# A change to a kernel

A Trainium2 kernel in Tile. Each change is traced through the code before it is run; then its result is given, and at the end why.

## The inputs

From the reference program:

~~~python
D_MODEL = 1024
BATCH = 1
SEQ = 512
DEPTH = 1
N_MEM = 256
D_MIX = D_MODEL
HEAD_DIM = 64
RET_WIDTH = D_MIX // 2
RWKV_WIDTH = D_MIX - RET_WIDTH
RET_HEADS = RET_WIDTH // HEAD_DIM
RWKV_HEADS = RWKV_WIDTH // HEAD_DIM
RET_CHUNK = 128
ROPE_BASE = 10000.0
DECAY_LORA = 64
AAA_LORA = 64
GATE_LORA = 160
RET_PROJ = 4 * RET_WIDTH
RWKV_PROJ = 3 * RWKV_WIDTH + DECAY_LORA + AAA_LORA + GATE_LORA
D_IN_PROJ = RET_PROJ + RWKV_PROJ
XATTN_HEADS = 4
XATTN_HEAD_DIM = D_MODEL // XATTN_HEADS
D_FF = 4 * D_MODEL
RMS_EPS = 1e-6
GN_EPS_RET = 1e-5
GN_EPS_RWKV = 64e-5
N_MIXERS = 4
N_HEADS_TOTAL = D_MODEL // HEAD_DIM
HPM = N_HEADS_TOTAL // N_MIXERS
GW = HPM * HEAD_DIM
MIX_WIDTH = GW * N_MIXERS
DIFF_QK_DIM = HEAD_DIM // 2
D_FF_2 = 2816
CONV_WIDTH = 3
NUM_BUCKETS = 32
MAX_EXACT = NUM_BUCKETS // 2
MAX_DISTANCE = 128
N_BIAS_HEADS = 2 * HPM
Q_BLOCK = 128
CMP_LEN = 32
CMP_STRIDE = 16
SEL_LEN = 64
N_SEL = 16
WINDOW = 512
FORCED_SCORE = 1.0e4
NEG = -1.0e30
EPS = 1e-6
def setup_inputs(seed=0):
    out = dict(first_inputs(seed))
    for name, value in second_inputs(seed + 1).items():
        if name != "x":
            out[name + "_2"] = value
    return out
def setup_inputs(seed=0):
    import zlib
    import numpy as np
    out = dict(_drawn_inputs(seed))
    spreads = {}
    factors = {'ret_gn_w': 2.909,
     'ret_gn_b': 6.914,
     'rwkv_w_up': 8.0,
     'rwkv_a0': 3.73,
     'rwkv_a_up': 3.728,
     'rwkv_k_k': 3.344,
     'rwkv_k_a': 2.977,
     'rwkv_gn_w': 3.242,
     'rwkv_gn_b': 8.0,
     'norm_xattn': 8.0,
     'norm_mem': 7.541,
     'norm_mix_g_2': 8.0,
     'norm_ffn_g_2': 8.0,
     'diff_qnorm_g_2': 8.0,
     'diff_knorm_g_2': 8.0,
     'diff_lambda_2': 24.256,
     'diff_subln_g_2': 41.865,
     'fox_qnorm_g_2': 8.0,
     'fox_knorm_g_2': 8.0,
     'fox_b_f_2': 36.571,
     'nsa_qnorm_g_2': 8.0,
     'nsa_knorm_g_2': 8.0,
     'ffn_conv_b_2': 23.691,
     'nsa_pe_2': 3.518}
    for name, (base, spread) in spreads.items():
        noise = np.random.default_rng([zlib.crc32(name.encode()), seed]).standard_normal(out[name].shape)
        drawn = base * np.exp(spread * noise) if base else spread * noise
        out[name] = __import__('jax').numpy.asarray(drawn.astype(out[name].dtype))
    for name, factor in factors.items():
        out[name] = (out[name] * factor).astype(out[name].dtype)
    return out
~~~

## The kernel

This version passes the check below. Parts that the changes do not touch are left out, as marked.

~~~python
import itertools
import math
from contextlib import ExitStack
import numpy as np
import concourse.bass as bass
import concourse.tile as tile
from concourse import mybir
F32 = mybir.dt.float32
F32R = mybir.dt.float32r
I32 = mybir.dt.int32
AF = mybir.ActivationFunctionType
OP = mybir.AluOpType
# ... lines 13 to 15 left out
S = 512
D = 1024
NT = 4
KT = 8
MEM = 256
FF = 4096
FF2 = 2816
EPS = 1e-6
# ... lines 24 to 31 stand in the diff
ADB = 2
ADQ = "scalar"
HOLD = (("mm", "mm", "mm", "ax"), ("ax", "ax"))
# ... lines 35 to 40 left out
BP = (0, 1, 2, 3)
# ... lines 42 to 60 left out
def _tables(x):
    f = np.float32
    sh = SH_PERM
    half = np.arange(128) // 64
# ... lines 65 to 70 left out
    t0["bones"] = (half[:, None] == half[None]).astype(f)
# ... lines 72 to 137 left out
def _chunk(w, cols, rows=None):
# ... lines 139 to 144 left out
    def add(w, cols, rows=None):
# ... lines 146 to 206 left out
def _pack(d):
    off, parts, o = {}, [], 0
    for n, a in d.items():
        a = np.ascontiguousarray(a)
        off[n] = (o, a.shape[1])
# ... lines 212 to 217 stand in the diff
        pool = lambda n, **k: ctx.enter_context(tc.tile_pool(name=n, **k))
        self.cst = pool("cst", bufs=1)
        self.wp = pool("wp", bufs=2)
        self.dr = pool("dr", bufs=1, space=DRAM)
        self.c = self.p = {}
        self.nc.scalar.preload_act_table_set(SILU)
        self.bias = {}
# ... lines 225 to 230 stand in the diff
        self.nc.scalar.dma_start(t, self.a[f"tab{i}"])
        for name, (o, w) in off.items():
            name = name[:-2] if name.endswith("_2") else name
            self.c[name] = t[:, o:o + w]
    def const(self, v, n=1):
        if v not in self.bias:
            t = self.cst.tile([128, 1], F32, name=f"b{len(self.bias)}")
            self.nc.gpsimd.memset(t, v)
            self.bias[v] = t
        return self.bias[v]
    def psum(self, **bufs):
        self.pbufs = bufs
        return self.tc.tile_pool(name="ps", bufs=1, space=PSUM, reuse_waits="tile")
    def bank(self, tag):
        return self.ps.tile([128, 512], F32, tag=tag, bufs=self.pbufs[tag], name=tag)
# ... lines 246 to 249 left out
    def act(self, out, in_, func=AF.Copy, **k):
        want = SETS.get(func)
        if want is None:
            return self.nc.scalar.activation(out=out, in_=in_, func=func, **k)
        if self.aset not in want:
            self.aset = want[0]
            load = self.nc.scalar.preload_act_table_set(self.aset).ins
            for x in self.aseg:
                self.after(load, x)
            self.aload, self.aseg = load, []
        i = self.nc.scalar.activation(out=out, in_=in_, func=func, **k)
        self.after(i.ins, self.aload)
        self.aseg.append(i.ins)
        return i
    def after(self, ins, first):
        dep = mybir.DependencyInfo(mybir.DependencyClass.NoSync, mybir.DependencyReason.DATA)
# ... lines 266 to 274 stand in the diff
    def mm(self, out, lhsT, rhs, start, stop, **k):
        return self.nc.tensor.matmul(out, lhsT, rhs, start=start, stop=stop, **k)
    def tr(self, out, in_):
        n = in_.shape[0]
        return self.nc.tensor.transpose(out, in_, self.c["ident"][:n, :n])
    def split(self, hi, lo, src):
        self.act(hi, src)
        self.tt(lo, src, hi.bitcast(F32), OP.subtract)
    def half(self, src, n, i):
        t = self.wp.tile([128, 1024], F32, tag="wraw", bufs=2, name="wraw")[:, :n]
        return t, src[:, i * n:(i + 1) * n]
    def halves(self, src):
        out = []
        for i in range(2):
            t, s = self.half(src, src.shape[1] // 2, i)
            self.nc.sync.dma_start(t, s)
            out.append(t)
        return out
    def fetch(self, nk, ncol, between=None):
        nc = self.nc
        n = nk * ncol
        src = self.a["weights"][self.woff:self.woff + 128 * n].rearrange("(p c) -> p c", p=128)
        self.woff += 128 * n
        hi, lo = [self.wp.tile([128, 2048], F32R, tag=t, name=t)[:, :n] for t in ("whi", "wlo")]
        for i in range(2):
            r, s = self.half(src, n // 2, i)
            for z in range(2 if between else 1):
                m = n // 4 if between else n // 2
# ... lines 303 to 309 stand in the diff
        return nk, ncol, v(hi), v(lo)
    def chunk(self):
        while len(self.wready) < 2 and self.plan:
            self.wready.append(self.fetch(*self.plan.pop(0)))
# ... lines 314 to 318 left out
    def gemm_t(self, acts, evac, n=512, base=0, kmajor=False, ks=None, sh=None, tag="mm", mid=None):
        nk, ncol, hi, lo = self.chunk()
        ah, al = acts
        if ks is not None:
            ah, al = (lambda k: acts[0](ks[k])), (lambda k: acts[1](ks[k]))
        cols = [slice(m * 128, m * 128 + 128) for m in range(ncol // 128)]
        if kmajor:
            bias = [()] * len(cols)
            if sh is not None:
                pool, s2 = sh
                pb = self.axps()[0:2, :ncol]
                for k in range(nk):
                    self.mm(pb, s2[:, k], hi[:, k], k == 0, False)
                    self.mm(pb, s2[:, k], lo[:, k], False, k == nk - 1)
# ... lines 333 to 335 left out
                for m, c in enumerate(cols):
# ... lines 337 to 341 left out
                bias = [(b[:, w + m:w + m + 1],) for m in range(len(cols))]
            tags = [tag] * len(cols) if isinstance(tag, str) else tag
            ps = [self.bank(z)[:, :n] for z in tags]
            for k in range(nk):
                if mid and k == mid[0]:
                    mid[1]()
                for c, o in zip(cols, ps):
                    self.mm3(o, hi[:, k, c], lo[:, k, c], ah(k), al(k), k == 0, k == nk - 1)
            self.flush()
            def drain(fn=evac):
# ... lines 352 to 355 left out
        else:
            drain = None
# ... lines 358 to 364 left out
        if not evac:
            return drain
        if kmajor:
            return drain()
        rest(evac, 0)
    def gemm_n(self, acts, evac, nt=NT, kmajor=False, tag="mm"):
        nk, ncol, hi, lo = self.chunk()
        ah, al = acts
        tok = lambda t: slice(128 * t, 128 * t + 128)
        if kmajor:
# ... lines 375 to 378 left out
            def drain(fn=evac):
                for t, o in enumerate(ps):
                    fn(t, 1, o.unsqueeze(1))
            return drain() if evac else drain
# ... lines 383 to 398 left out
        self.act(y, ms, AF.Ln, bias=self.const(eps))
        self.act(y, y, AF.Exp, scale=-0.5)
# ... lines 401 to 408 left out
    def first_norm(self, GA, p1, pr, xp):
# ... lines 410 to 420 left out
        drain = [self.gemm_n(self.acts_of(raw), None, kmajor=i == 0) for i in range(2)]
# ... lines 422 to 446 left out
        return self.acts_of(raw), tabs, scaled, rc, finish, drain
# ... lines 448 to 493 left out
    def ret_half(self, u, acts, rt, tabs, rc=None, finish=None, drain=None):
# ... lines 495 to 500 left out
        def rope(dst, scale):
            def evac(t0, n, ps):
# ... lines 503 to 508 left out
                for z in range(2):
                    sn = sins[:, t, z].unsqueeze(2).broadcast_to([128, n, 4, 32])
                    src = ps.rearrange("p i (h z e) -> p i h z e", z=2, e=32)[:, :, :, 1 - z]
# ... lines 512 to 527 left out
        if drain:
            drain[0](rope(qN, None))
            drain[1](rope(kN, gk))
# ... lines 531 to 616 left out
    def rwkv(self, acts, GA, p1, pers, rw):
# ... lines 618 to 620 left out
        lo, gl = self.rwkv_lora(acts)
# ... lines 622 to 710 left out
        self.act(Pt, sgw, AF.Exp, scale=-KAPPA, bias=self.const(OFFS))
        Q = sgw[:, :, 1:]
        ch = lambda t: t.rearrange("p (c i) -> p c i", i=64)
        self.act(Q, Q, AF.Exp, scale=KAPPA, bias=self.const(-OFFS))
# ... lines 715 to 717 left out
        self.act(sq, k, AF.Square, scale=p["k_k"][:, col])
# ... lines 719 to 722 left out
        self.act(rn, rn, AF.Ln, scale=2.0 ** 30)
        self.act(rn, rn, AF.Exp, scale=-0.5, bias=self.const(15.0 * math.log(2.0)))
# ... lines 725 to 748 left out
        to = self.pers.tile([128, 8, 32], F32, name=f"to{j}")
# ... lines 750 to 808 left out
    def rwkv_b(self, j):
# ... lines 810 to 812 left out
        src = self.tsc[j].rearrange("u b s t -> (u b) (s t)")
# ... lines 814 to 820 left out
        for s in range(31):
# ... lines 822 to 824 left out
            eng = nc.gpsimd if j in BP else nc.vector
# ... lines 826 to 829 left out
        dst = self.nsc[j].rearrange("u b (c q) t -> q (u b) c t", q=4)
# ... lines 831 to 834 left out
        W, bN, h2, pc, to = st["R"], st["bN"], st["h2"], st["pc"], st["to"]
# ... lines 836 to 925 left out
    def mem_kv(self, GA):
# ... lines 927 to 947 left out
        hh, hl, fh, fl = t[:, 0], t[:, 1], f[:, 0], f[:, 1]
# ... lines 949 to 972 left out
        return tuple(pool.tile([128, KT, S], F32R, tag=tag + z, name=tag + z) for z in "hl")
    def sumsq(self, pool, acc, k, src, scale=None, tag="sq", eng=None):
# ... lines 975 to 982 left out
        self.act(hi, src, AF.Copy, scale=scale)
        self.stt(lo, src, scale, hi.bitcast(F32), OP.mult, OP.subtract)
    def out_proj(self, GB, xp, y, o, X, drain):
# ... lines 986 to 992 left out
        for d in drain:
            d(ev)
        return h, acc
    def xattn(self, GA, GB, GC, xp, qp, X, h, acc):
        nc, c = self.nc, self.c
        kv = tuple(GC.tile([128, 4096], F32R, tag="GC" + z, name="GC" + z) for z in "hl")
        def reload(i):
            for z, raw in enumerate(self.halves(self.kvs[:, 2048 * i:2048 * i + 2048])):
                g = slice(2048 * i + 1024 * z, 2048 * i + 1024 * z + 1024)
                self.split(kv[0][:, g], kv[1][:, g], raw)
# ... lines 1003 to 1006 left out
        def scales():
# ... lines 1008 to 1011 left out
            half = xp.tile([128, NT], F32, name="qhalf")
# ... lines 1013 to 1023 left out
        def scores(hd, q):
            P = qp.tile([128, NT, MEM], F32, tag="xP", bufs=XPB, name="xP")
            for g in range(2):
# ... lines 1027 to 1035 left out
                sm = xp.tile([128, 2], F32, tag="xsm", bufs=2, name="xsm")
# ... lines 1037 to 1082 left out
    def mlp(self, GA, GB, GC, xp, mp, X, h, acc, p2):
# ... lines 1084 to 1087 left out
        s1 = xp.tile([128, S], F32, tag="acc", bufs=2, name="s1")
        s2 = xp.tile([128, S], F32, tag="acc2", name="s2")
# ... lines 1090 to 1119 left out
    def ada_step(self, ap, g, k):
# ... lines 1121 to 1123 left out
        src = self.a["ada"][2048 * 128 * (8 * g + k):2048 * 128 * (8 * g + k + 1)].rearrange("(p c) -> p c", p=128)
# ... lines 1125 to 1153 left out
    def shift_pair(self, pool, i):
        v = pool.tile([128, KT, 2], F32R, name=f"sh{i}")
        m = self.mods(i)
        self.act(v[:, :, 0], m)
        self.tt(v[:, :, 1], m, v[:, :, 0].bitcast(F32), OP.subtract)
        return v
    def second_norm(self, op, s1, s2):
        self.stt(s2, s1, EPS, s2, OP.mult, OP.add)
        q2 = self.axps()
        self.mm(q2, self.c["omean"], s2, True, True)
        return self.nrsqrt(op, q2, EPS * EPS, "comb")
    def final_scale(self, op, s1):
        q1 = self.axps()
        self.mm(q1, self.c["omean"], s1, True, True)
        return self.nrsqrt(op, q1, EPS, "rf"), self.halved(op, self.p["norm_final"], "gfin")
    def adaptive(self, h, X, A, r, sh, tmp):
        for k in range(KT):
            t = tmp[:, k]
            a, s = A[:, k:k + 1], sh[:, k:k + 1]
            self.stt(t, X[:, k], a, r, OP.mult, OP.mult)
            self.act(h[0][:, k], t, AF.Identity, bias=s)
            self.stt(h[1][:, k], t, s, h[0][:, k].bitcast(F32), OP.add, OP.subtract)
# ... lines 1176 to 1178 left out
        ps = self.axps()
# ... lines 1180 to 1184 left out
    def bias_view(self, t, x0, n, step=1):
        return t[:, 511 - x0::-step][:, :n]
    def bias_tile(self, t, h):
# ... lines 1188 to 1194 stand in the diff
        self.act(x, ps)
        self.act(sq, ps, AF.Square)
        def finish():
            ss = self.axps()
            self.mm(ss, c["bmean"] if d == 64 else c["bmean32"], sq, True, True)
# ... lines 1200 to 1205 stand in the diff
            finish()
    def flush(self):
        todo, self.pending = self.pending, []
        for f in todo:
            f()
    def soft_rows(self, pool, maps, fac, own=False):
        nc = self.nc
        nm = len(maps)
# ... lines 1214 to 1222 stand in the diff
                    nc.gpsimd.memset(e[:, n:], 0.0)
                e = e[:, :n]
            elif own:
                e = bias
            else:
                e = pool.tile([128, 512], F32, tag="E", bufs=self.nE, name="E")[:, :n]
            nc.vector.tensor_tensor_reduce(out=e, in0=ps, in1=bias, scale=1.0, scalar=-3.0e38,
                                           op0=OP.add, op1=OP.max, accum_out=mx[:, z:z + 1])
            E.append(e)
        self.ts(mx[:, :nm], mx[:, :nm], -1.0)
        for z in range(nm):
            self.act(E[z], E[z], AF.Exp, bias=mx[:, z:z + 1], accum_out=sm[:, z:z + 1])
        nc.vector.reciprocal(sm[:, :nm], sm[:, :nm])
        for f in fac:
            f(sm)
        return E, sm
    def weighted(self, pool, po, i, items):
        nc = self.nc
        PT = []
        for z, (P, row, v) in enumerate(items):
# ... lines 1243 to 1256 left out
            PT.append(t)
        blk = slice(128 * i, 128 * i + 128)
# ... lines 1259 to 1262 left out
        for z in range(0, len(items), 2):
            grp = list(range(z, min(z + 2, len(items))))
            for j in range(i + 1):
                for y in grp:
# ... lines 1267 to 1272 left out
                    o = po[64 * h:64 * h + 64, blk]
                    if v is None:
# ... lines 1275 to 1281 stand in the diff
        lam_init = 0.8 - 0.6 * math.exp(0.0)
        g = {}
        for z, (n, f) in enumerate((("dq", -0.5 * 32.0 ** -0.5), ("dk", -0.5), ("fq", -0.5 * 0.125), ("fk", -0.5),
                                    ("nq", -0.5 * 0.125), ("nkc", -0.5), ("nsw", -0.5),
# ... lines 1286 to 1299 stand in the diff
                    def early(m, ps, b):
                        self.tt(ts[m], ps, comb, OP.mult)
                        self.ts(ts[m], ts[m], b, scale, OP.add, OP.mult)
                    return drain(early)
                self.gemm_t(acts, ev, kmajor=kmajor, tag="pt" if kmajor else "mm")
            return ts, run
        def v_chunk():
            v = []
            def run():
                v.append(ap.tile([128, NT, 256], F32, tag="v", bufs=2, name="v"))
                self.gemm_n(acts, lambda t, n, ps: self.act(v[0][:, t:t + n], ps))
            return v, run
        def rows(hh, z=None):
            return slice(64 * hh, 64 * hh + 64) if z is None else slice(64 * hh + 32 * z, 64 * hh + 32 * z + 32)
# ... lines 1314 to 1327 stand in the diff
                    x = qa.tile([128, S], F32, tag="qkx", bufs=2, name="qkx")
                    self.act(x, ps)
                    nc.gpsimd.memset(kcx[:, :, :, 31:32], 0.0)
                    for z in range(2):
                        for e in range(2):
                            v = x[rows(z), e:]
                            src = bass.AP(v.tensor, v.offset, [list(v.ap[0]), [2, 16], [16, 31]])
# ... lines 1335 to 1345 stand in the diff
        def rest_chunk():
            dv.append(ap.tile([128, NT, 256], F32, tag="v", bufs=2, name="v"))
            halves = [self.chunk() for _ in range(2)]
            for t in range(NT):
                ps = self.mmps()[:, :400]
                for k in range(KT):
                    _, _, hi, lo = halves[k // 4]
                    tok = slice(128 * t, 128 * t + 128)
                    self.mm3(ps, acts[0](k)[:, tok], acts[1](k)[:, tok], hi[:, k % 4], lo[:, k % 4], k == 0, k == KT - 1)
# ... lines 1355 to 1357 left out
            self.act(gate, rest[:, :, 128:140], AF.Exp, scale=-1.0)
            self.ts(gate, gate, 1.0, None, OP.add)
            nc.vector.reciprocal(gate, gate)
        def bias_set(h0):
            ts = []
            for hd in range(4):
                t = ap.tile([128, 512], F32, tag="bt", bufs=4, name="bt")
                self.bias_tile(t, h0 + hd)
                ts.append(t)
# ... lines 1367 to 1371 left out
        nc.vector.tensor_reduce(lam[:, 0:2], lt, axis=AX.X, op=OP.add)
        self.act(lam[:, 0:2], lam[:, 0:2], AF.Exp)
        self.tt(lam[:, 2:3], lam[:, 1:2], lam[:, 0:1], OP.subtract)
        self.ts(lam[:, 3:4], lam[:, 2:3], lam_init, None, OP.subtract)
# ... lines 1376 to 1378 left out
        kc2 = ap.tile([128, 32], F32, name="kc2")
        vc = ap.tile([32, 64], F32, name="vc")
        self.vc = vc
        def phi_run():
            pc = self.axps()
            for z in range(2):
                for l in range(16):
                    f = 1024 * z + 64 * l
                    self.mm(pc[rows(z), 0:32], phi[:, f:f + 64], kcx[:, z, l], l == 0, l == 15)
# ... lines 1388 to 1394 left out
            for z in range(2):
                self.stt(kc2[rows(z)], kcv[0:64], g["nkc"][0:64], r[0:64], OP.mult, OP.mult)
# ... lines 1397 to 1403 stand in the diff
            for m in range(2):
                st = {}
# ... lines 1406 to 1421 stand in the diff
                                                  sm[:, 0:6].rearrange("p (b h) -> p b h", b=3), gv, OP.mult)]
                        if i == 0:
# ... lines 1424 to 1430 stand in the diff
                            st["po"] = self.bank("po")
                        E = st.pop(i)
                        full = lambda e: bass.AP(e.tensor, e.offset, [list(e.ap[0]), [1, 32]])
                        items = [(full(E[0]), 0, None), (full(E[1]), 1, None),
                                 (E[2], 0, vs), (E[3], 1, vs), (E[4], 0, vw), (E[5], 1, vw)]
                        self.weighted(ap, st["po"], i, items)
# ... lines 1437 to 1443 stand in the diff
            for m in range(2):
                st = {}
# ... lines 1446 to 1455 stand in the diff
                        for hh in range(2):
                            self.ts(E[2 * hh], E[2 * hh], sm[:, 2 * hh:2 * hh + 1])
                            self.stt(E[2 * hh], E[2 * hh + 1], sm[:, 2 * hh + 1:2 * hh + 2], E[2 * hh], OP.mult, OP.add)
                        st[i] = E
                    def s2(m=m, i=i, st=st):
                        if i == 0:
                            st["po"] = self.bank("po")
                        E = st.pop(i)
                        vh = heads_of(dv[0], 0)
                        self.weighted(ap, st["po"], i, [(E[0], 0, vh(2 * m)), (E[2], 1, vh(2 * m + 1))])
                        if i == NT - 1:
                            self.qk_norm(qa, st["po"], 64, g["sub"], [(o[:, m], slice(0, 128))])
                    yield s1, s2
        fq, fq_run = qk_chunk("q", 64, g["fq"])
        fk, fk_run = qk_chunk("k", 64, g["fk"])
        fv, fv_run = v_chunk()
        cq = ap.tile([128, NT, 4], F32, name="fcq")
        cum = ap.tile([4, S], F32, name="fcum")
        def f_setup():
            fl = qa.tile([128, S], F32, tag="qkx", bufs=2, name="fl")[0:4]
# ... lines 1476 to 1478 left out
            self.act(fl, pf[0:4], AF.Identity, bias=p["bf"][0:4])
            fa = qa.tile([128, S], F32, tag="qks", bufs=2, name="fa")[0:4]
            self.act(fa, fl, AF.Abs)
            self.act(fa, fa, AF.Exp, scale=-1.0)
            self.act(fa, fa, AF.Ln, bias=self.const(1.0)[0:4])
            self.stt(fl, fl, 0.0, fa, OP.min, OP.subtract)
# ... lines 1485 to 1489 left out
        def f_units():
            for m in range(2):
                st = {}
                for i in range(NT):
                    def s1(m=m, i=i, st=st):
                        maps = []
                        n = 128 * (i + 1)
                        for hh in range(2):
                            hd = 2 * m + hh
                            if i == 0:
                                pn = self.axps()
                                self.mm(pn, c["nsel"][0:4, 128 * hd:128 * hd + 128], cum, True, True)
                                st["n", hh] = ap.tile([128, S], F32, tag="bt", bufs=4, name="nck")
                                self.act(st["n", hh], pn)
# ... lines 1504 to 1510 stand in the diff
                        st[i] = E
                    def s2(m=m, i=i, st=st):
                        if i == 0:
                            st["po"] = self.bank("po")
                        E = st.pop(i)
                        vh = heads_of(fv[0], 0)
                        self.weighted(ap, st["po"], i, [(E[0], 0, vh(2 * m)), (E[1], 1, vh(2 * m + 1))])
                        if i == NT - 1:
                            self.act(o[:, 2 + m], st["po"])
                    yield s1, s2
        sv, sv_run = v_chunk()
        def s_units():
            for m in range(2):
                st = {}
                for i in range(NT):
                    def s1(m=m, i=i, st=st):
                        n = 128 * (i + 1)
                        E = []
                        for hh in range(2):
                            ps = self.axps()[:, :n]
                            self.mm(ps, sq_[m][rows(hh), 128 * i:128 * i + 128], sk[m][rows(hh), :n], True, True)
                            z = ap.tile([128, 512], F32, tag="E", bufs=self.nE, name="E")[:, :n]
                            self.tt(z, ps, c["negs"][:, 384 - 128 * i:512], OP.add)
                            a = ap.tile([128, 512], F32, tag="E", bufs=self.nE, name="E")[:, :n]
                            self.act(a, z, AF.Abs)
                            self.act(a, a, AF.Exp, scale=-1.0)
                            self.act(a, a, AF.Ln, bias=self.const(1.0))
                            self.stt(a, z, 0.0, a, OP.max, OP.add)
                            nc.vector.tensor_tensor_scan(a[:, ::-1], c["ones"][:, 0:1].broadcast_to([128, n]),
                                                         a[:, ::-1], 0.0, OP.mult, OP.add)
                            self.tt(z, z, a, OP.subtract, nc.gpsimd)
                            self.act(z, z, AF.Exp)
                            E.append(z)
                        st[i] = E
                    def s2(m=m, i=i, st=st):
                        if i == 0:
                            st["po"] = self.bank("po")
                        E = st.pop(i)
                        vh = heads_of(sv[0], 0)
                        self.weighted(ap, st["po"], i, [(E[0], 0, vh(2 * m)), (E[1], 1, vh(2 * m + 1))])
                        if i == NT - 1:
                            self.act(o[:, 4 + m], st["po"])
                    yield s1, s2
# ... lines 1554 to 1560 stand in the diff
        units = itertools.chain(s_units(), n_units(), d_units(), f_units())
        ahead = []
        for u in range(-LA, 32):
# ... lines 1564 to 1569 left out
            if nxt:
                nxt[0]()
                ahead.append(nxt[1])
            self.flush()
            if u >= 0:
# ... lines 1575 to 1580 stand in the diff
        acts = self.acts_of(h)
        gs = []
        for i in range(2):
            z = fp.tile([128, S + 2], F32, name=f"gs{i}")
            nc.gpsimd.memset(z[:, 0:2], 0.0)
            gs.append(z)
        f = 0
        for g, nk in enumerate((8, 8, 6)):
            u = self.pair(GA, "GA") if g % 2 == 0 else self.pair(GC, "GC")
            for i in range(nk):
                st = {}
                def ev(m, ps, b=None):
                    if m == 0:
# ... lines 1594 to 1596 left out
                        else:
                            self.tt(x[:, 2:], ps, r, OP.mult)
                            self.act(x[:, 2:], x[:, 2:], AF.Identity, bias=b)
                        t = fp.tile([128, S], F32, tag="ft", bufs=2, name="ft")
                        self.ts(t, x[:, 0:S], p["cw0"][:, f:f + 1], p["cb"][:, f:f + 1])
                        self.stt(t, x[:, 1:S + 1], p["cw1"][:, f:f + 1], t, OP.mult, OP.add)
                        self.stt(t, x[:, 2:S + 2], p["cw2"][:, f:f + 1], t, OP.mult, OP.add)
                        self.act(t, t, AF.Silu)
                        st["t"] = t
                    else:
# ... lines 1607 to 1609 left out
                        else:
                            v = fp.tile([128, S], F32, tag="ft", bufs=2, name="fv")
                            self.tt(v, ps, r, OP.mult)
                            self.stt(t, v, b, t, OP.add, OP.mult)
                        self.split(u[0][:, i], u[1][:, i], t)
                if f < RAW2:
                    drain[f](ev)
# ... lines 1617 to 1620 left out
            def ev2(m, ps):
                x = X[:, m]
                self.stt(x, ps, gt[:, m:m + 1], x, OP.mult, OP.add)
# ... lines 1624 to 1627 left out
    def run(self, plan, out):
        nc, tc = self.nc, self.tc
        self.plan = list(plan)
        d = lambda n, s: self.dr.tile(s, F32, name=n)
        self.tsc, self.nsc = d("tsc", [4, 8, 4, 32, 32]), d("nsc", [4, 8, 4, 32, 32])
        self.mns = d("mns", [128, KT, MEM])
# ... lines 1634 to 1639 stand in the diff
        pps = ExitStack()
        self.ps = pps.enter_context(self.psum(mm=3, ax=5))
        ga, xs = ExitStack(), ExitStack()
        GA = ga.enter_context(left("GA"))
        with right("p1") as p1:
            with right("pr") as pr:
                with right("xin") as xp, right("ret") as rt:
                    acts, tabs, scaled, rc, finish, drain = self.first_norm(GA, p1, pr, xp)
                    self.hgw = pr.tile([128, 4], F32, name="hgwr")
                    self.ts(self.hgw, self.p["ret_gn_w"], -0.5)
                    acts = self.ret_half(0, acts, rt, scaled, rc, finish, drain)
# ... lines 1651 to 1654 left out
            with right("pers") as pers, right("rw") as rw:
                y, o, drain = self.rwkv(acts, GA, p1, pers, rw)
                self.ada_setup()
            X = xs.enter_context(left("X")).tile([128, KT, S], F32, name="X")
            GB = xs.enter_context(left("GB"))
            xp = xs.enter_context(left("xp"))
            h, acc = self.out_proj(GB, xp, y, o, X, drain)
        gb = ExitStack()
        p2 = gb.enter_context(right("p2"))
        with right("bv") as bp:
            self.bias_tables(bp)
        with right("GC") as GC:
            with right("qp") as qp:
                h, acc = self.xattn(GA, GB, GC, xp, qp, X, h, acc)
            self.load_tables(p2, 3)
# ... lines 1670 to 1677 stand in the diff
        pps = ExitStack()
        self.ps = pps.enter_context(self.psum(mm=2, ax=3, pt=2, po=1))
        sh = (op, self.shift_pair(op, 0))
        h = self.pair(GA, "GA")
        norm = []
        def stats():
            norm.append(self.second_norm(op, s1, s2))
            self.adaptive(h, X, A, norm[0], self.mods(0), tmp)
        drain = self.gemm_t(self.acts_of(raw), None, kmajor=True, sh=sh, mid=(MID2, stats))
        comb, = norm
# ... lines 1688 to 1697 stand in the diff
        order = [0, 1, 4, 5, 6, 7, 2, 3]
        gt = self.mods(2)
        og = []
        with left("at") as ap:
            o = []
            def split_o():
                self.flush()
                og.append(self.pair(GA, "GA"))
                for z, k in enumerate(order[:6]):
                    self.split(og[0][0][:, z], og[0][1][:, z], o[0][:, k])
            def ev(m, ps):
                X = xl[0]
                self.stt(X[:, m], ps, gt[:, m:m + 1], X[:, m], OP.mult, OP.add)
            def partial(i):
                return lambda: self.gemm_t(self.acts_of(og[0]), ev, base=2 * i)
            def residual():
                X = xl[0]
                for k in range(KT):
                    self.stt(X[:, k], X[:, k], gfin[:, k:k + 1], rf, OP.mult, OP.mult)
            fill = [residual, split_o] + [partial(i) for i in range(4)]
            attn.send((h, ap, op, o, fill))
            qa.close()
        pps.close()
        og, o, X = og[0], o[0], xl[0]
        for z, k in enumerate(order[6:]):
            self.split(og[0][:, 6 + z], og[1][:, 6 + z], o[:, k])
        with left("GB2") as GB, left("GC2") as GC, right("fp") as fp, self.psum(mm=5, ax=3) as self.ps:
            raw = self.pair(GC, "GC")
            A = fp.tile([128, KT], F32, name="n3A")
            self.ts(A, self.mods(4), -0.5, -0.5)
            self.tt(A, A, self.p["norm_ffn_g"], OP.mult)
            def ev2(m, ps):
                x = X[:, m]
# ... lines 1731 to 1733 left out
            for i in range(2):
                self.gemm_t(self.acts_of(og), ev2, base=4 * i, ks=[6, 7])
# ... lines 1736 to 1738 left out
            def stats():
                ss = self.axps()
                self.mm(ss, self.c["omean"], acc, True, True)
                rs.append(self.nrsqrt(fp, ss, EPS, "r3"))
                tmp = op.tile([128, KT, S], F32, tag="o", name="h3t")
                self.adaptive(h, X, A, rs[0], self.mods(3), tmp)
            if RAW2 == 2:
                drain = [self.gemm_t(self.acts_of(raw), None, kmajor=True, sh=sh)]
                stats()
                drain.append(self.gemm_t(self.acts_of(raw), None, kmajor=True, sh=sh))
            else:
                drain = [self.gemm_t(self.acts_of(raw), None, kmajor=True, sh=sh, mid=(MID, stats))]
            self.ffn2(GA, GC, fp, X, drain, rs[0], h, out)
        gb.close()
        ga.close()
def kernel(**inputs):
# ... lines 1755 to 1770 left out
    phi = x["nsa_phi_w_2"][0].reshape(2, 16, 2, 64, 64).transpose(2, 3, 0, 1, 4)
# ... lines 1772 to 1782 left out
~~~

## The check

Each version is built for the chip and then run in the instruction-level simulator with its race detector on. The run must end, and the outputs must be finite and agree with the reference within bounds. A version can fail by a data race, a semaphore race, a deadlock, NaN or inf, wrong values, a read of memory that it has not written, or a refusal by the build. The simulator fills memory that was never written with NaN and refuses most reads of bytes that still belong to an earlier tile. Tile gives a tile its slot at its first write; tiles of one tag take their slots in the order in which the code first writes them, while other ready work may be reordered; a deadlock over slots is found when the kernel is built.

## Change 1, to the kernel above

~~~diff
--- before.py
+++ after.py
@@ -24,8 +24,15 @@
 LNEXP, SILU, SIGM = "natural_log_exp_and_others", "silu_and_others", "sigmoid_and_others"
 SETS = {AF.Ln: (LNEXP,), AF.Exp: (LNEXP,), AF.Silu: (SILU,), AF.Sin: (SILU,), AF.Sigmoid: (SIGM,), AF.Tanh: (SIGM, SILU)}
 NE = 10
+KB = 1
+QR = 4
+NP = (0, 1)
+QE = "gpsimd"
+SE = "sync"
+LE = "sync"
+WP = ()
 PEND = 1
-FI = (0, 1, 3, 4, 9, 12, 15, 17, 19, 22, 23, 24, 25, 27, 30, 32)
+FI = (1, 1, 1, 2, 9, 12, 15, 17, 19, 22, 22, 24, 24, 27, 27, 30, 32)
 LA = 2
 RAW2 = 1
 MID = 2
@@ -212,6 +219,11 @@
         o += a.shape[1]
         parts.append(a)
     return off, np.ascontiguousarray(np.concatenate(parts, axis=1))
+class _Halves:
+    def __init__(self, tiles):
+        self.tiles = tiles
+    def __getitem__(self, i):
+        return self.tiles[i[1] // 4][:, i[1] % 4]
 class _Program:
     def __init__(self, tc, ctx, a, offs):
         self.tc, self.nc, self.a, self.ctx, self.offs = tc, tc.nc, a, ctx, offs
@@ -225,6 +237,7 @@
         self.woff = 0
         self.aset, self.aload, self.aseg = None, None, []
         self.wready, self.pending = [], []
+        self.wpool = ()
     def load_tables(self, pool, i):
         off, n = self.offs[i]
         t = pool.tile([128, n], F32, name=f"tab{i}")
@@ -266,9 +279,9 @@
         self.tc.add_manual_dep(ins, first.name, dep, reason="table")
     def tt(self, out, a, b, op, eng=None):
         return (eng or self.nc.vector).tensor_tensor(out, a, b, op=op)
-    def ts(self, out, a, s1, s2=None, op0=OP.mult, op1=OP.add):
+    def ts(self, out, a, s1, s2=None, op0=OP.mult, op1=OP.add, eng=None):
         if s2 is None:
-            return self.nc.vector.tensor_scalar(out, a, s1, None, op0=op0)
+            return (eng or self.nc.vector).tensor_scalar(out, a, s1, None, op0=op0)
         return self.nc.vector.tensor_scalar(out, a, s1, s2, op0=op0, op1=op1)
     def stt(self, out, a, s, b, op0, op1):
         return self.nc.vector.scalar_tensor_tensor(out, a, s, b, op0=op0, op1=op1)
@@ -303,7 +316,8 @@
                 c = slice(z * m, (z + 1) * m)
                 d = slice(i * n // 2 + z * m, i * n // 2 + (z + 1) * m)
                 self.nc.sync.dma_start(r[:, c], s[:, c])
-                self.split(hi[:, d], lo[:, d], r[:, c])
+                self.act(hi[:, d], r[:, c])
+                self.tt(lo[:, d], r[:, c], hi[:, d].bitcast(F32), OP.subtract, self.nc.gpsimd if i in self.wpool else None)
                 if between:
                     between(2 * i + z)
         v = lambda t: t.rearrange("p (k c) -> p k c", k=nk)
@@ -1188,7 +1202,7 @@
         src = self.bsc
         ap = bass.AP(src.tensor, src.offset + 640 * h, [[1, 128], [1, 512]])
         self.nc.gpsimd.dma_start(t, ap)
-    def qk_norm(self, pool, ps, d, gain, outs):
+    def qk_norm(self, pool, ps, d, gain, outs, post=None):
         c = self.c
         x = pool.tile([128, S], F32, tag="qkx", bufs=2, name="qkx")
         sq = pool.tile([128, S], F32, tag="qks", bufs=2, name="qks")
@@ -1200,6 +1214,8 @@
             r = self.nrsqrt(pool, ss, EPS, "qks", bufs=2)
             for o, rows in outs:
                 self.stt(o, x[rows], gain[rows], r[rows], OP.mult, OP.mult)
+            if post:
+                post()
         if PEND:
             self.pending.append(finish)
         else:
@@ -1214,9 +1230,10 @@
         mx = pool.tile([128, 8], F32, tag="mx", bufs=3, name="mx")
         sm = pool.tile([128, 8], F32, tag="sm", bufs=3, name="sm")
         E = []
-        for z, (q, k, i, n, bias) in enumerate(maps):
+        for z, (q, k, n, bias) in enumerate(maps):
             ps = self.axps()[:, :n]
-            self.mm(ps, q[:, 128 * i:128 * i + 128], k[:, :n], True, True)
+            for x, y in enumerate(k):
+                self.mm(ps, q, y[:, :n], x == 0, x == len(k) - 1)
             if n <= 32:
                 e = pool.tile([128, 32], F32, tag="Es", bufs=4, name="Es")
                 if n < 32:
@@ -1275,7 +1292,7 @@
                         self.mm(o, self.vc, PT[y], st, sp)
                     else:
                         self.mm(o, v[j], PT[y][:, 128 * j:128 * j + 128], st, sp)
-    def block2_attn(self, drain, comb, x2, reload, qa):
+    def block2_attn(self, drain, comb, phi, reload, half, qa):
         nc, c, p = self.nc, self.c, self.p
         self.nE = NE
         gains = qa.tile([128, 12], F32, name="gains")
@@ -1286,14 +1303,23 @@
                                     ("sub", -0.5 * (1.0 - lam_init)))):
             g[n] = gains[:, z:z + 1]
             self.ts(g[n], p[n], f)
-        def qk_chunk(n, d, gain, scale=None, drain=None):
+        def spill(t, dst):
+            for w in range(2):
+                z = ap.tile([128, S], F32R, tag="E", bufs=self.nE, name="hl")
+                if w:
+                    self.tt(z, t, hi.bitcast(F32), OP.subtract)
+                else:
+                    self.act(z, t)
+                    hi = z
+                getattr(nc, SE).dma_start(dst[w], z)
+        def qk_chunk(n, d, gain, scale=None, drain=None, post=None):
             ts = []
             def run(kmajor=False):
                 pool = qa if n == "q" else ap
-                ts.extend(pool.tile([128, S], F32, tag=f"{n}{m}", bufs=2, name=f"{n}{m}") for m in range(2))
+                ts.extend(pool.tile([128, S], F32, tag=f"{n}{m}", bufs=2 if n == "q" else KB, name=f"{n}{m}") for m in range(2))
                 def ev(m, ps):
                     if d:
-                        self.qk_norm(qa, ps, d, gain, [(ts[m], slice(0, 128))])
+                        self.qk_norm(qa, ps, d, gain, [(ts[m], slice(0, 128))], post and (lambda: post(m, ts[m])))
                     else:
                         self.act(ts[m], ps, AF.Copy, scale=scale)
                 if drain:
@@ -1314,14 +1340,26 @@
         sq_, sq_run = qk_chunk("q", 0, None, 0.125, drain)
         sk, sk_run = qk_chunk("k", 0, None, 1.0)
         sq_run()
+        self.wpool = WP
         h, ap, op, ol, fill = yield
         acts = self.acts_of(h)
         sk_run(True)
-        nq, nq_run = qk_chunk("q", 64, g["nq"])
-        ks2 = qa.tile([128, S], F32, name="ks2")
-        kw2 = qa.tile([128, S], F32, name="kw2")
-        xf = x2.rearrange("p k s -> p (k s)")
-        phi, kcx = xf[:, :2048], xf[:, 2048:3072].rearrange("p (z m b) -> p z m b", z=2, b=32)
+        def load_n():
+            nst.append(half("nst", F32R).rearrange("p (b w) s -> p b w s", w=2))
+            for z in range(2):
+                for b in range(2):
+                    getattr(nc, LE).dma_start(nst[0][rows(z), b], self.nks[:, rows(b)].rearrange("w p s -> p w s"))
+        def query(src, i, ws):
+            n = 128 // len(ws) // 32 * 32
+            t = ap.tile([128, 512], F32R, tag="qr", bufs=QR, name="qr").rearrange("p (h s) -> p h s", s=128)
+            for x, w in enumerate(ws):
+                getattr(nc, QE).dma_start(t[n * x:n * x + n, :128 // n],
+                                    src[w].rearrange("(h p) s -> p h s", p=n)[:, :, 128 * i:128 * i + 128])
+            return t
+        nst = []
+        nq, nq_run = qk_chunk("q", 64, g["nq"], post=lambda m, t: spill(t, self.nqs[m]))
+        ks = qa.tile([128, S], F32, name="ks")
+        kcx = half("kcx").rearrange("p k s -> p (k s)")[:, :1024].rearrange("p (z m b) -> p z m b", z=2, b=32)
         def nk_run():
             def ev(m, ps):
                 if m == 0:
@@ -1335,11 +1373,9 @@
                             pe = p["pe"][rows(z), e::2].unsqueeze(2).broadcast_to([64, 16, 31])
                             self.tt(kcx[rows(e), z, :, 0:31], src, pe, OP.add)
                 else:
-                    self.qk_norm(qa, ps, 64, g["nsw"], [
-                        (ks2[0:64], slice(0, 64)), (ks2[64:128], slice(0, 64)),
-                        (kw2[0:64], slice(64, 128)), (kw2[64:128], slice(64, 128))])
+                    self.qk_norm(qa, ps, 64, g["nsw"], [(ks, slice(0, 128))], lambda: spill(ks, self.nks))
             self.gemm_t(acts, ev)
-        dq, dq_run = qk_chunk("q", 32, g["dq"])
+        dq, dq_run = qk_chunk("q", 32, g["dq"], post=lambda m, t: spill(t, self.dqs[m]))
         rest = ap.tile([128, NT, 144], F32, name="rest")
         gate = ap.tile([128, NT, 12], F32, name="gate")
         dv = []
@@ -1397,7 +1433,7 @@
             pv = self.axps()
             nc.tensor.transpose(pv[0:32, 0:64], kcv[64:128, :], c["ident"][64:128, 64:128])
             self.act(vc, pv[0:32, 0:64])
-            reload()
+            load_n()
         nb = bias_set(4)
         def n_units():
             vs, vw = heads_of(rest, 0)(0), heads_of(rest, 64)(0)
@@ -1406,16 +1442,17 @@
                 for i in range(NT):
                     def s1(m=m, i=i, st=st):
                         maps = []
+                        blk = slice(128 * i, 128 * i + 128)
+                        qr = query(self.nqs[m], i, (0, 1))
                         for b in range(3):
                             for hh in range(2):
                                 bt = nb[2 * m + hh]
-                                q = nq[m][rows(hh)]
                                 if b == 0:
                                     n = 7 + 8 * i
-                                    maps.append((q, kc2[rows(hh)], i, n, self.bias_view(bt, 415 - 128 * i, n, 16)))
+                                    maps.append((nq[m][rows(hh), blk], [kc2[rows(hh)]], n, self.bias_view(bt, 415 - 128 * i, n, 16)))
                                 else:
                                     n = 128 * (i + 1)
-                                    maps.append((q, (ks2 if b == 1 else kw2)[rows(hh)], i, n,
+                                    maps.append((qr[:, hh], [nst[0][:, b - 1, w] for w in range(2)], n,
                                                  self.bias_view(bt, 384 - 128 * i, n)))
                         gv = gate[:, i].rearrange("p (b h) -> p b h", b=3)[:, :, 2 * m:2 * m + 2]
                         fac = [lambda sm: self.tt(sm[:, 0:6].rearrange("p (b h) -> p b h", b=3),
@@ -1424,7 +1461,7 @@
                             fac.append(lambda sm: self.tt(sm[:, 0:2], sm[:, 0:2], c["cvalid"].broadcast_to([128, 2]), OP.mult))
                         E, sm = self.soft_rows(ap, maps, fac)
                         for z in range(6):
-                            self.ts(E[z], E[z], sm[:, z:z + 1])
+                            self.ts(E[z], E[z], sm[:, z:z + 1], eng=nc.gpsimd if z in NP else None)
                         st[i] = E
                     def s2(m=m, i=i, st=st):
                         if i == 0:
@@ -1437,7 +1474,15 @@
                         if i == NT - 1:
                             self.act(o[:, 6 + m], st["po"])
                     yield s1, s2
-        dk, dk_run = qk_chunk("k", 32, g["dk"])
+        def load_d(m):
+            db[m] = half("dst", F32R)
+            for x, w in enumerate((0, 0, 1)):
+                getattr(nc, LE).dma_start(db[m][32 * x:32 * x + 32], self.dks[m, w].rearrange("(r p) s -> p r s", p=32))
+        def post_dk(m, t):
+            spill(t, self.dks[m])
+            if m == 0:
+                load_d(0)
+        dk, dk_run = qk_chunk("k", 32, g["dk"], post=post_dk)
         db = {}
         def d_units():
             db["t"] = bias_set(0)
@@ -1446,10 +1491,13 @@
                 for i in range(NT):
                     def s1(m=m, i=i, st=st):
                         maps = []
+                        if i == m == 0:
+                            load_d(1)
+                        qr = query(self.dqs[m], i, (0, 1, 0))
                         for hh in range(2):
                             for z in range(2):
-                                r = rows(hh, z)
-                                maps.append((dq[m][r], dk[m][r], i, 128 * (i + 1),
+                                r = 2 * hh + z
+                                maps.append((qr[0:96, r], [db[m][0:96, r]], 128 * (i + 1),
                                              self.bias_view(db["t"][2 * m + hh], 384 - 128 * i, 128 * (i + 1))))
                         fac = [lambda sm: self.ts(sm[:, 1:4:2], sm[:, 1:4:2], nlam)]
                         E, sm = self.soft_rows(ap, maps, fac)
@@ -1504,7 +1552,7 @@
                             bt = ap.tile([128, 512], F32, tag="E", bufs=self.nE, name="fbt")
                             self.stt(bt[:, :n], st["n", hh][:, :n], cq[:, i, hd:hd + 1],
                                      c["neg"][:, 384 - 128 * i:512], OP.add, OP.add)
-                            maps.append((fq[m][rows(hh)], fk[m][rows(hh)], i, n, bt[:, :n]))
+                            maps.append((fq[m][rows(hh), 128 * i:n], [fk[m][rows(hh)]], n, bt[:, :n]))
                         E, sm = self.soft_rows(ap, maps, [], True)
                         for z in range(2):
                             self.ts(E[z], E[z], sm[:, z:z + 1])
@@ -1554,7 +1602,7 @@
         sv_run()
         o = op.tile([128, KT, S], F32, tag="o", name="o")
         ol.append(o)
-        todo = [nq_run, nk_run, rest_chunk, phi_run, dq_run, dk_run, f_setup, fq_run, fk_run, fv_run] + fill
+        todo = [nq_run, nk_run, rest_chunk, phi_run, dq_run, dk_run, f_setup, fq_run, fk_run, fv_run, reload] + fill
         fills = {}
         for u, f in zip(FI, todo):
             fills.setdefault(u, []).append(f)
@@ -1575,6 +1623,7 @@
                 ahead.pop(0)()
         for f in fills.get(32, ()):
             f()
+        self.wpool = ()
         yield
     def ffn2(self, GA, GC, fp, X, drain, r, h, out):
         nc, p = self.nc, self.p
@@ -1634,6 +1683,9 @@
         self.rts, self.qbs, self.ybs = d("rts", [4, 128, S]), d("qbs", [4, 128, 8, 64]), d("ybs", [4, 128, 2, S])
         self.kvs, self.xs, self.yrs = d("kvs", [128, 4096]), d("xs", [128, 4096]), d("yrs", [128, 2048])
         self.bsc = d("bsc", [8, 640])
+        r = lambda n, s: self.dr.tile(s, F32R, name=n)
+        self.nqs, self.nks = r("nqs", [2, 2, 128, S]), r("nks", [2, 128, S])
+        self.dqs, self.dks = r("dqs", [2, 2, 128, S]), r("dks", [2, 2, 128, S])
         right = lambda n: tc.tile_pool(name=n, bufs=1, side="right", reuse_waits="tile")
         left = lambda n: tc.tile_pool(name=n, bufs=1, reuse_waits="tile")
         x3 = lambda ap: ap.rearrange("p (k s) -> p k s", s=S)
@@ -1670,8 +1722,9 @@
             with right("mp") as mp:
                 s1, s2, A, raw = self.mlp(GA, GB, GC, xp, mp, X, h, acc, p2)
         xp2 = gb.enter_context(right("X2"))
-        X2 = xp2.tile([128, KT, S], F32, tag="x", name="phi")
-        nc.scalar.dma_start(X2.rearrange("p k s -> p (k s)")[:, :2048], self.a["phi"])
+        half = lambda n, dt=F32: xp2.tile([128, 4, S], dt, tag="x", bufs=2, name=n)
+        phi = half("phi").rearrange("p k s -> p (k s)")
+        nc.scalar.dma_start(phi, self.a["phi"])
         op = gb.enter_context(right("O"))
         tmp = op.tile([128, KT, S], F32, tag="o", name="h2t")
         pps.close()
@@ -1688,10 +1741,12 @@
         rf, gfin = self.final_scale(op, s1)
         xl = []
         def reload():
-            xl.append(xp2.tile([128, KT, S], F32, tag="x", name="X2"))
-            nc.scalar.dma_start(xl[0], x3(self.xs))
+            t = [half(f"X{i}") for i in range(2)]
+            for i in range(2):
+                nc.scalar.dma_start(t[i], x3(self.xs)[:, 4 * i:4 * i + 4])
+            xl.append(_Halves(t))
         qa = ExitStack()
-        attn = self.block2_attn(drain, comb, X2, reload, qa.enter_context(right("qa")))
+        attn = self.block2_attn(drain, comb, phi, reload, half, qa.enter_context(right("qa")))
         next(attn)
         xs.close()
         acc = op.tile([128, S], F32, name="acc")
~~~

### Trace

1. The hunks in order.
- Constants: `KB`, `QR`, `NP`, `QE`, `SE`, `LE` and `WP` are new, and `FI` has 17 entries.
- `_Halves` indexes two tiles, and `self.wpool` is new.
- `ts` takes an engine. `fetch` writes out its split.
- `qk_norm` takes `post`. `soft_rows` takes a sliced query and a list of keys.
- `spill` writes hi and lo to DRAM through tag `E`. The k tags get `KB`=1 slots.
- `load_n` and `query` read DRAM into `nst` and `qr`. `ks` replaces `ks2` and `kw2`, and `kcx` is its own half tile.
- `load_d` and `post_dk` are new. n, d and f units pass new maps.
- `reload` moves into `todo`. Four F32R DRAM tiles appear. Tag `x` becomes two [128,4,512] slots.

2. Schedule. `todo` has 11 entries plus 6 in `fill`, 17 in all, matching `FI`. nq, nk and rest run at u=1, phi at 2, dq at 9, dk at 12, f_setup at 15, fq at 17, fk at 19, fv and reload at 22, residual and split_o at 24, and the partials at 27, 27, 30 and 32. The order of `chunk()` calls stays nq, nk, rest, dq, dk, fq, fk, fv, so `woff` still meets the same weights.

3. Is each spilled tensor written before its load? `nk_run` queues its finish at u=1, and a `self.flush()` at u=1 runs it. `load_n` is at the end of `phi_run` at u=2. With `LA`=2, the first n unit (8) issues s1 around u=6. dk finishes at u=12, while unit 16 issues s1 near u=14. Producer code precedes each consumer, and Tile orders DRAM tile accesses with semaphores.

4. Slots of tag `x`. First writes come as phi, kcx, nst, dst0, dst1, X0, X1.
- nst needs phi's or kcx's slot. Both have their last reads in the `phi_run` matmuls, ahead of `load_n()`.
- dst0 takes the other slot at u=12.
- dst1 needs nst's slot. The last n s1 is unit 15, at u=13, and `load_d(1)` is at u=14.
- X0 and X1 at u=22 follow the last d s1 (unit 23, u=21).
No cycle shows here.

5. Tags k and q. sk's last read is unit 7's s1 at u=5, dk comes at 12, and dk's reads now end in `spill`, before fk at 19. One slot is enough. q keeps two slots: sq/dq share one and nq holds the other. fq at 17 comes after nq's last read at 13.

6. Query shapes. With `ws=(0,1)`, n is 64, so `t[0:64,:2]` gets hi and `t[64:128,:2]` gets lo. `qr[:, hh]` is [128,128], and `nst` holds the same key rows on both halves, so summing over w gives (qh+ql)(kh+kl). With three entries, 128//3=42 gives n=32 and destinations 0:32, 32:64 and 64:96. Keys are hi, hi, lo against queries hi, lo, hi: qh·kh + ql·kh + qh·kl. The index `2*hh+z` matches row 64hh+32z. Partitions 96:128 of `qr` and `db` are never read. The mathematics holds.

7. For f units, `128 * i:n` is 128 wide, since n=128(i+1). In n units the compressed map uses `nq[m][rows(hh), blk]`, F32 against F32 `kc2`. The others are F32R on both sides, accumulating from x==0 to the last key in one bank.

8. Does `spill` exhaust `E`? Three n units at four tiles are 12 requests against 10 slots, so later tiles wait on an earlier `s2`. Spill adds two short requests, freed by their DMA. `s2` of the oldest unit reads neither, so the printed lines show no cycle, though part of `weighted` is left out.

9. GpSimd scaling: `eng=nc.gpsimd if z in NP` touches E[0], E[1] and `sm`, all SBUF tiles. No PSUM operand reaches GpSimd. `wpool` is empty, so the weight split stays on Vector.

10. `_Halves`: `X[:, k]` gives `i[1]`=k, tile k//4, column k%4. The printed uses all have that form; some readers of X in `ffn2` are left out.

11. Space: `qr` adds 4×2048=8192 bytes and `KB` returns 2×2048=4096; `qa` loses 2048. Growth is 2048 bytes per partition. The total cannot be formed.

12. Are the new DMAs legal for their queues? `SE = "sync"` issues `getattr(nc, SE).dma_start(dst[w], z)`. `z` is `ap.tile([128, S], F32R, ...)` and `dst` comes from `r = lambda n, s: self.dr.tile(s, F32R, name=n)`. `LE = "sync"` loads `nst` and `db`, also F32R, from those tiles. The section "SWDGE vs HWDGE vs iDMA" of the Trainium skill says that a float32r source is taken as float32, so that any float32r destination makes the transfer a cast, that casts belong to GpSimd's queue alone, and that the build enforces this. Equal declared types therefore do not close the question.

13. Do the printed passing lines get round that rule? `wraw` is F32, `halves` loads F32, and `self.kvs` is F32 and is split again after loading. None of the printed DMAs has an F32R destination. `query` uses `QE = "gpsimd"`, which the rule allows, but `spill` and both loads do not, and no `bitcast(F32)` stands on either side. The first offending instruction is traced when nq's finish runs `post` at u=1.

14. Weighing. The dataflow, slots and shapes hold on paper. The one rule that goes against the change is the F32R destination on the sync queue, certain on every schedule if the builder applies it as stated, and met before simulation. The deliberate mix of queues leaves real doubt whether this builder treats F32R to F32R as a cast. The forecast is a refusal by the build, with a pass as the main alternative.

Verdict before the run: the build refuses it (chance of passing: 47 in 100).

### Result

The version was refused by the build.

~~~text
ValueError: only gpsimd can initiate dmas that cast (dtypes that differ, or float32r to float32r), but attempted to cast in_=AP(tensor=Tile(name='hl_8589', shape=VecI64([128, 512]), dtype=dt.float32r, base_partition=0, manual_sbuf_range=None, manual_base_name=None, donated_from=None), offset=0, ap=[[512, 128], [1, 512]], const_val=None, runtime_checks=(), dep_tracking_offset=None) to out=AP(tensor=Tile(name='nqs_74', shape=VecI64([2, 2, 128, 512]), dtype=dt.float32r, base_partition=0, manual_sbuf_range=None, manual_base_name=None, donated_from=None), offset=0, ap=[[512, 128], [1, 512]], const_val=None, runtime_checks=(), dep_tracking_offset=None)
  line 1218, in finish: post()
  line 1322, in <lambda>: self.qk_norm(qa, ps, d, gain, [(ts[m], slice(0, 128))], post and (lambda: post(m, ts[m])))
  line 1360, in <lambda>: nq, nq_run = qk_chunk("q", 64, g["nq"], post=lambda m, t: spill(t, self.nqs[m]))
  line 1314, in spill: getattr(nc, SE).dma_start(dst[w], z)
~~~

## Trying a fix

Steps 12 and 13 found this: the message's `hl_8589` to `nqs_74`, float32r on both sides, is the `SE` store in `spill`. `LE` puts the same slip in `load_n` and `load_d`. Both can go on GpSimd's queue, which `query` already uses and which keeps the tiles float32r.

~~~diff
--- before.py
+++ after.py
@@ -29,6 +29,6 @@
 NP = (0, 1)
 QE = "gpsimd"
-SE = "sync"
-LE = "sync"
+SE = "gpsimd"
+LE = "gpsimd"
 WP = ()
 PEND = 1
~~~

Every printed float32r DMA now starts on the queue that the message permits, and values already rounded to float32r should survive the transfer. Code order, slots and space stay the same. GpSimd's queue now also carries the stores and the loads that wait for tag `x`, so a slot deadlock or a total over the SBUF size, hidden until now, may show. The printed order gives no cycle, so a pass is more likely. Chance of passing: 76 in 100.

The patched version passed the check.

The run confirms that the patch cures the fault for the check: the spill stores and both loads build on `gpsimd`, and the simulated program ends with values within bounds; nothing was run on a chip. It gives up the sync queue for these transfers. F32 DRAM tiles with `bitcast(F32)` on the SBUF side are another place to mend. `SE` and `LE` were not tested apart.

## Why change 1 failed

The deciding rule comes from the Trainium skill's DMA page: only GpSimd's queue may cast, and a float32r destination always counts as a cast, because its source is read as float32. Before the change the printed fetches and reloads moved F32 data and formed the hi and lo parts on chip with `self.act` and `self.tt`, so the rule had nothing to refuse.

On a chip. The build refuses this version, so no program exists and nothing reaches a chip.

The trace in hindsight. The decision came in step 12, which matched the F32R tiles on the sync queue with the cast rule; step 13 named the first call, the `post` of nq. Recounted: 17 `FI` entries against 11 + 6 in `todo`, 128//3 = 42 rounded down to 32, and 8192 - 4096 - 2048 = 2048 bytes of growth all hold.

Step 14 kept "real doubt" whether F32R to F32R counts as a cast; the refusal settles it. Steps 8, 10 and 11 rested partly on left-out lines in `weighted`, `ffn2` and the pool totals. The patched version changes only the two queue names and keeps the slots, query shapes and code order of steps 2 to 7, so its pass speaks against those doubts.

To carry over. When a change adds a DMA on sync or scalar to or from a float32r tile, check the destination's type as well as equality of types: float32r to float32r is a cast that only gpsimd may start, while float32 views on both sides make it a plain copy.
